# Reordering of the opening phase's weight, modulation and norm work, with a larger activation ring and a changed destination in the output-projection loop

A Trainium2 kernel in Tile, reviewed for correctness before it was run.

## The reference

~~~python
import jax, jax.numpy as jnp
from jax import lax
import numpy as np
D_MODEL = 2048
BATCH = 1
SEQ = 512
DEPTH = 1
EPS = 1e-6
N_MOD = 6
POOL_WINDOWS = (2, 4, 8, 16)
POOL_GROUPS = 4
POOL_WIDTH = D_MODEL
POOL_GDIM = POOL_WIDTH // POOL_GROUPS
RET_HEADS = 8
RET_DK = D_MODEL // RET_HEADS
RET_DV = 2 * RET_DK
RET_QK_WIDTH = RET_HEADS * RET_DK
RET_V_WIDTH = RET_HEADS * RET_DV
RET_CHUNK = 128
ROPE_BASE = 10000.0
SPLITS = (POOL_WIDTH, RET_QK_WIDTH, RET_QK_WIDTH, RET_V_WIDTH, RET_V_WIDTH, D_MODEL, D_MODEL)
IN_COLS = sum(SPLITS)
PEER_HEADS = 8
PEER_NKEYS = 128
PEER_N_EXPERTS = PEER_NKEYS * PEER_NKEYS
PEER_QDIM = 256
PEER_HALF = PEER_QDIM // 2
PEER_TOPK_HALF = 16
PEER_TOPK = 16
PEER_TOKEN_BLOCK = 128
kernel_name = 'hybrid_pool_retention_peer_adaln'
def rmsnorm(x, gain):
    xf = x.astype(jnp.float32)
    y = xf * lax.rsqrt(jnp.mean(xf * xf, axis=-1, keepdims=True) + EPS)
    return (y * gain.astype(jnp.float32)).astype(x.dtype)
def modulate(xn, shift, scale):
    return xn * (1 + scale[:, None, :]) + shift[:, None, :]
def head_layernorm(y, gain):
    B, S, H, dv = y.shape
    yf = y.astype(jnp.float32)
    mu = jnp.mean(yf, axis=-1, keepdims=True)
    var = jnp.mean(jnp.square(yf - mu), axis=-1, keepdims=True)
    yn = ((yf - mu) * lax.rsqrt(var + EPS)).reshape(B, S, H * dv)
    return (yn * gain.astype(jnp.float32)).astype(y.dtype)
def causal_window_mean(u, w):
    S = u.shape[1]
    cs = jnp.cumsum(u.astype(jnp.float32), axis=1)
    lag = jnp.pad(cs, ((0, 0), (w, 0), (0, 0)))[:, :S]
    count = jnp.minimum(jnp.arange(1, S + 1), w).astype(jnp.float32)
    return ((cs - lag) / count[None, :, None]).astype(u.dtype)
def pool_mixer(u, pool_w, pool_scale):
    B, S, _ = u.shape
    ug = u.reshape(B, S, POOL_GROUPS, POOL_GDIM)
    pooled = jnp.stack(
        [causal_window_mean(ug[:, :, g], w) - ug[:, :, g] for g, w in enumerate(POOL_WINDOWS)], axis=2)
    mixed = jnp.einsum('bsgc,gcd->bsgd', pooled, pool_w)
    return mixed.reshape(B, S, POOL_WIDTH) * pool_scale
def rotary(t, positions):
    dh = t.shape[-1]
    inv_freq = ROPE_BASE ** (-jnp.arange(0, dh, 2, dtype=jnp.float32) / dh)
    ang = positions.astype(jnp.float32)[..., None] * inv_freq
    cos = jnp.cos(ang)[:, :, None, :].astype(t.dtype)
    sin = jnp.sin(ang)[:, :, None, :].astype(t.dtype)
    t1, t2 = jnp.split(t, 2, axis=-1)
    return jnp.concatenate([t1 * cos - t2 * sin, t2 * cos + t1 * sin], axis=-1)
def retention(q, k, v):
    B, S, H, dk = q.shape
    dv = v.shape[-1]
    C = RET_CHUNK
    nC = S // C
    log_g = jnp.log(1.0 - 2.0 ** (-5.0 - jnp.arange(H, dtype=jnp.float32)))
    idx = jnp.arange(C, dtype=jnp.float32)
    diff = idx[:, None] - idx[None, :]
    decay_intra = jnp.where(diff[None] >= 0,
                            jnp.exp(jnp.maximum(diff, 0.0)[None] * log_g[:, None, None]), 0.0)
    q_dec = jnp.exp((idx + 1.0)[None, :] * log_g[:, None])
    k_dec = jnp.exp((C - 1.0 - idx)[None, :] * log_g[:, None])
    chunk_dec = jnp.exp(C * log_g)
    def to_chunks(t):
        return t.reshape(B, nC, C, H, t.shape[-1]).transpose(1, 0, 3, 2, 4)
    def step(state, inp):
        qi, ki, vi = inp
        scores = jnp.einsum('bhid,bhjd->bhij', qi, ki) * decay_intra
        inner = jnp.einsum('bhij,bhjv->bhiv', scores, vi)
        cross = jnp.einsum('bhid,bhdv->bhiv', qi * q_dec[None, :, :, None], state)
        new_state = state * chunk_dec[None, :, None, None] + jnp.einsum(
            'bhjd,bhjv->bhdv', ki * k_dec[None, :, :, None], vi)
        return new_state, inner + cross
    state0 = jnp.zeros((B, H, dk, dv), jnp.float32)
    _, out = lax.scan(step, state0, (to_chunks(q), to_chunks(k), to_chunks(v)))
    return out.transpose(1, 0, 3, 2, 4).reshape(B, S, H, dv).astype(v.dtype)
def peer_ffn(xn, w_query, sub_keys, expert_u, expert_v):
    B, S, D = xn.shape
    q = (xn @ w_query).reshape(B, S, PEER_HEADS, 2, PEER_HALF)
    s = jnp.einsum('bshpc,hpnc->bshpn', q, sub_keys)
    top_s, top_i = lax.top_k(s, PEER_TOPK_HALF)
    cand_s = (top_s[..., 0, :, None] + top_s[..., 1, None, :]).reshape(B, S, PEER_HEADS, -1)
    cand_e = (top_i[..., 0, :, None] * PEER_NKEYS + top_i[..., 1, None, :]).reshape(B, S, PEER_HEADS, -1)
    best_s, best_pos = lax.top_k(cand_s, PEER_TOPK)
    experts = jnp.take_along_axis(cand_e, best_pos, axis=-1)
    gates = jax.nn.softmax(best_s.astype(jnp.float32), axis=-1).astype(xn.dtype)
    T = B * S
    nb = T // PEER_TOKEN_BLOCK
    xt = xn.reshape(nb, PEER_TOKEN_BLOCK, D)
    et = experts.reshape(nb, PEER_TOKEN_BLOCK, PEER_HEADS * PEER_TOPK)
    gt = gates.reshape(nb, PEER_TOKEN_BLOCK, PEER_HEADS * PEER_TOPK)
    def block(args):
        xb, eb, gb = args
        u = expert_u[eb]
        v = expert_v[eb]
        act = jax.nn.gelu(jnp.einsum('td,tkd->tk', xb, u))
        return jnp.einsum('tk,tkd->td', gb * act, v)
    out = lax.map(block, (xt, et, gt))
    return out.reshape(B, S, D)
def setup_inputs(seed: int = 0) -> dict:
    key = jax.random.key(seed)
    ks = jax.random.split(key, 18)
    L = DEPTH
    D = D_MODEL
    def nrm(k, shape, scale):
        return jax.random.normal(k, shape, jnp.float32) * scale
    return {
        'x': nrm(ks[0], (BATCH, SEQ, D), 1.0),
        'c': nrm(ks[1], (BATCH, D), 1.0),
        'positions': jnp.broadcast_to(jnp.arange(SEQ, dtype=jnp.int32), (BATCH, SEQ)),
        'norm_mix_gain': 1.0 + nrm(ks[2], (L, D), 0.02),
        'w_ada': nrm(ks[3], (L, D, N_MOD * D), 0.5 * D ** -0.5),
        'b_ada': nrm(ks[4], (L, N_MOD * D), 0.02),
        'w_in': nrm(ks[5], (L, D, IN_COLS), D ** -0.5),
        'pool_w': nrm(ks[6], (L, POOL_GROUPS, POOL_GDIM, POOL_GDIM), POOL_GDIM ** -0.5),
        'pool_scale': 1.0 + nrm(ks[7], (L, POOL_WIDTH), 0.02),
        'ret_norm_gain': 1.0 + nrm(ks[8], (L, RET_V_WIDTH), 0.02),
        'w_branch_pool': nrm(ks[9], (L, POOL_WIDTH, D), POOL_WIDTH ** -0.5),
        'w_branch_ret': nrm(ks[10], (L, RET_V_WIDTH, D), RET_V_WIDTH ** -0.5),
        'w_out': nrm(ks[11], (L, D, D), D ** -0.5),
        'norm_ffn_gain': 1.0 + nrm(ks[12], (L, D), 0.02),
        'peer_w_query': nrm(ks[13], (L, D, PEER_HEADS * PEER_QDIM), D ** -0.5),
        'peer_sub_keys': nrm(ks[14], (L, PEER_HEADS, 2, PEER_NKEYS, PEER_HALF), PEER_HALF ** -0.5),
        'peer_u': nrm(ks[15], (L, PEER_N_EXPERTS, D), D ** -0.5),
        'peer_v': nrm(ks[16], (L, PEER_N_EXPERTS, D), PEER_HEADS ** -0.5),
        'final_norm_gain': 1.0 + nrm(ks[17], (D,), 0.02),
    }
def reference(x, c, positions, norm_mix_gain, w_ada, b_ada, w_in, pool_w, pool_scale, ret_norm_gain,
              w_branch_pool, w_branch_ret, w_out, norm_ffn_gain, peer_w_query, peer_sub_keys, peer_u, peer_v,
              final_norm_gain):
    B, S, _ = x.shape
    cond = jax.nn.silu(c)
    split_points = [int(p) for p in np.cumsum(SPLITS)[:-1]]
    for l in range(DEPTH):
        mod = cond @ w_ada[l] + b_ada[l]
        sh1, sc1, g1, sh2, sc2, g2 = jnp.split(mod, N_MOD, axis=-1)
        hn = modulate(rmsnorm(x, norm_mix_gain[l]), sh1, sc1)
        proj = hn @ w_in[l]
        u_pool, q, k, v, g_ret, a_pool, a_ret = jnp.split(proj, split_points, axis=-1)
        pool_out = pool_mixer(u_pool, pool_w[l], pool_scale[l])
        q = rotary(q.reshape(B, S, RET_HEADS, RET_DK), positions)
        k = rotary(k.reshape(B, S, RET_HEADS, RET_DK), positions) * (RET_DK ** -0.5)
        y = retention(q, k, v.reshape(B, S, RET_HEADS, RET_DV))
        ret_out = jax.nn.silu(g_ret) * head_layernorm(y, ret_norm_gain[l])
        merged = (jax.nn.sigmoid(a_pool) * (pool_out @ w_branch_pool[l])
                  + jax.nn.sigmoid(a_ret) * (ret_out @ w_branch_ret[l]))
        x = x + g1[:, None, :] * (merged @ w_out[l])
        fn = modulate(rmsnorm(x, norm_ffn_gain[l]), sh2, sc2)
        x = x + g2[:, None, :] * peer_ffn(fn, peer_w_query[l], peer_sub_keys[l], peer_u[l], peer_v[l])
    return rmsnorm(x, final_norm_gain)
_drawn_inputs = setup_inputs
def setup_inputs(seed=0):
    import zlib
    import numpy as np
    out = dict(_drawn_inputs(seed))
    spreads = {}
    factors = {'norm_mix_gain': 8.0,
     'b_ada': 3.012,
     'pool_scale': 28.539,
     'ret_norm_gain': 35.066,
     'norm_ffn_gain': 52.528,
     'final_norm_gain': 7.901}
    for name, (base, spread) in spreads.items():
        noise = np.random.default_rng([zlib.crc32(name.encode()), seed]).standard_normal(out[name].shape)
        drawn = base * np.exp(spread * noise) if base else spread * noise
        out[name] = __import__('jax').numpy.asarray(drawn.astype(out[name].dtype))
    for name, factor in factors.items():
        out[name] = (out[name] * factor).astype(out[name].dtype)
    return out
~~~

## The kernel before

This version passed the check below.

Parts that the change does not touch are left out, as marked.

~~~python
from contextlib import ExitStack
import numpy as np
import concourse.bass as bass
import concourse.tile as tile
from concourse import mybir
from concourse.masks import make_identity
FT = mybir.dt.float32
FR = mybir.dt.float32r
I32 = mybir.dt.int32
U32 = mybir.dt.uint32
AF = mybir.ActivationFunctionType
OP = mybir.AluOpType
AX = mybir.AxisListType
P = 128
T = 512
D = 2048
KT = D // P
TT = T // P
HEADS = 8
EPS = 1e-6
GC = 16
G = 8
NG = 128
ND = T - NG
GROUPS = (1, 3, 2, 0)
UP_ADA = (3, 3, 2, 2, 2, 2, 2, 0)
MIXES = (5, 11, 17, 23)
ADA_TURNS = {1: (0,), 2: (1,), 3: (2, 3), 4: (4,), 5: (5,), 6: (6, 7), 7: (8,), 8: (9,), 9: (10, 11), 10: (12,),
             11: (13,), 12: (14,), 13: (15,)}
MAGIC = 12582912.0
TWO_PI = 6.283185307179586476925
def _pieces(value, grids):
# ... lines 33 to 39 left out
class Mixer:
# ... lines 41 to 43 left out
    def pool(self, name, bufs=1, **kw):
        return self.ctx.enter_context(self.tc.tile_pool(name=name, bufs=bufs, **kw))
    def pools(self):
        self.ps = self.pool("ps", 8, space=bass.MemoryType.PSUM)
        self.dram = self.pool("dr", 1, space=bass.MemoryType.DRAM)
        self.const = self.pool("const", 1)
        self.raw = self.pool("raw", 3)
        self.wh = self.pool("wh", 3)
        self.wl = self.pool("wl", 3)
        self.ring_scope = ExitStack()
        self.ring = self.ring_scope.enter_context(self.tc.tile_pool(name="ring", bufs=36))
    def bank(self, cols=T):
        b = self.ps.tile([P, T], FT, name="bank")
        return b[:, :cols] if cols != T else b
    def split(self, src, h, l, eng=None):
        nc = self.nc
        nc.scalar.copy(out=h, in_=src)
        (eng or nc.vector).tensor_tensor(out=l, in0=src, in1=h.bitcast(FT), op=OP.subtract)
    def ring_pair(self, src, cols=T):
        h = self.ring.tile([P, T], FR, name="act")
        l = self.ring.tile([P, T], FR, name="act")
# ... lines 65 to 67 left out
    def mm3(self, out, w, x, start, stop):
        mm = self.nc.tensor.matmul
        mm(out, w[0], x[0], start=start, stop=False)
        mm(out, w[0], x[1], start=False, stop=False)
        mm(out, w[1], x[0], start=False, stop=stop)
    def stream(self, chunks):
        self.todo = list(chunks)
        self.loaded = []
        self.ready = []
        self.fill()
    ahead = 3
    low_engine = None
    low_turns = False
    converted = 1
    def fill(self):
        while self.todo and len(self.loaded) < self.ahead:
            src, consume, *pool = self.todo.pop(0)
            t = (pool[0] if pool else self.raw).tile([P, D], FT, name="rawc")
            dst = t if len(src.shape) == 2 else t.rearrange("p (e d) -> p e d", e=src.shape[1])
            self.nc.sync.dma_start(out=dst, in_=src)
            self.loaded.append([t, consume, 0])
    def consume(self):
        t, consume, _ = self.loaded.pop(0)
        consume(t)
        self.fill()
    def convert(self, eng=None, pair=None):
        while self.loaded and self.loaded[0][1] is not None:
            self.consume()
        if not self.loaded:
            return
        c = self.loaded[0]
        t, _, s = c
        h, l = (pair or self.next_pair)()
        if self.low_turns:
            self.low_engine = None if self.low_engine else self.nc.gpsimd
        self.split(t[:, s * 1024:(s + 1) * 1024], h, l, eng or self.low_engine)
        self.ready.append((h, l))
        c[2] += 1
        if c[2] == 2:
            self.loaded.pop(0)
            self.fill()
    extra_pair = None
    pairs_made = 0
    cycle = 4
    def pair_of(self, pool, other=None):
        return pool.tile([P, D // 2], FR, name="whc"), (other or pool).tile([P, D // 2], FR, name="wlc")
# ... lines 114 to 118 left out
    def half(self):
        if not self.ready:
            self.convert()
        r = self.ready.pop(0)
        while self.loaded and len(self.ready) < self.converted:
            self.convert()
        return r
    def gemm_t(self, x, chunks=1, n=T):
        out = self.bank(n)
        total = 16 * chunks
        for k in range(total):
            if k % 8 == 0:
                h, l = self.half()
            s = slice((k % 8) * P, (k % 8 + 1) * P)
            self.mm3(out, (h[:, s], l[:, s]), x[k], k == 0, k == total - 1)
            if k % 8 == 7:
                self.tick()
        return out
    due = ()
    def after(self, n, fn):
        self.due = list(self.due) + [[n, fn]]
    def tick(self):
# ... lines 141 to 148 left out
    def flush(self):
        while self.due:
            self.tick()
    def ada(self, j):
        nc = self.nc
        def consume(t):
            nc.vector.scalar_tensor_tensor(
                out=t, in0=t, scalar=1.0, in1=self.cond, op0=OP.mult, op1=OP.mult,
                accum_out=self.mod[:, j:j + 1])
        return (self.a["w_ada"][j], consume)
    def mod_done(self, part):
        s = slice(part * KT, (part + 1) * KT)
        m = self.nc.vector.tensor_tensor
        m(out=self.mod[:, s], in0=self.mod[:, s], in1=self.bada[:, s], op=OP.add)
    def square(self, total, x, first, tmp, eng=None):
# ... lines 164 to 167 left out
        q = tmp.tile([P, T], FT, name="sq")
        nc.scalar.activation(out=q, in_=x, func=AF.Square)
        (eng or nc.vector).tensor_tensor(out=total, in0=total, in1=q, op=OP.add)
    def warm_sqrt(self, after):
        t = self.const.tile([P, 1], FT, name="warm")
        self.nc.scalar.activation(out=t, in_=after, func=AF.Sqrt)
    def inv_rms(self, totals, pool, lo=0, hi=T):
        return self.spread(self.diagonals(self.token_rms(totals, pool, lo, hi), pool), lo)
    def token_rms(self, totals, pool, lo=0, hi=T):
        nc, n = self.nc, (hi - lo) // P
        ss = self.bank()
        for t in range(n):
            for i, x in enumerate(totals):
                nc.tensor.matmul(ss[:, t:t + 1], x[:, t * P:(t + 1) * P], self.ones[:, 0:1],
                                 start=i == 0, stop=i == len(totals) - 1)
        return self.newton(ss[:, :n], pool, 1.0 / D, [P, n], f"rm{lo}")
    def diagonals(self, r, pool):
        out = []
        for t in range(r.shape[1]):
            d = pool.tile([P, P], FT, name="diag", bufs=4)
            self.nc.vector.tensor_scalar(out=d, in0=self.ident, scalar1=r[:, t:t + 1], scalar2=None, op0=OP.mult)
            out.append(d)
        return out
    def spread(self, diagonals, lo=0):
        rb = self.bank()
        for t, d in enumerate(diagonals):
            self.nc.tensor.matmul(rb[:, lo + t * P:lo + (t + 1) * P], self.ones, d, start=True, stop=True)
        return rb
    def newton(self, ss, pool, scale, shape, name):
        nc = self.nc
        v = pool.tile(shape, FT, name=name + "v", bufs=1)
        r = pool.tile(shape, FT, name=name + "r", bufs=1)
        t = pool.tile(shape, FT, name=name + "t", bufs=1)
# ... lines 201 to 208 left out
    def constants(self):
        nc, a, c = self.nc, self.a, self.const
        self.ones = c.tile([P, P], FT, name="ones")
        nc.vector.memset(self.ones, 1.0)
        self.ident = c.tile([P, P], FT, name="ident")
        make_identity(nc, self.ident)
        self.iota = c.tile([P, P], FT, name="iota")
        nc.gpsimd.dma_start(out=self.iota, in_=a["iota"].to_broadcast([P, P]))
        self.mod = c.tile([P, 96], FT, name="mod")
        self.bada = c.tile([P, 96], FT, name="bada")
        self.gains = c.tile([P, 3, KT], FT, name="gains")
        self.rgain = c.tile([P, 32], FT, name="rgain")
        self.sc = c.tile([P, 2, KT], FT, name="sc")
        nc.scalar.dma_start(out=self.bada, in_=a["b_ada"])
        for i, n in enumerate(("norm_mix_gain", "pool_scale", "norm_ffn_gain")):
            (nc.gpsimd if i else nc.scalar).dma_start(out=self.gains[:, i, :], in_=a[n])
        nc.gpsimd.dma_start(out=self.rgain, in_=a["ret_norm_gain"])
    def condition(self, pool):
        self.cond = pool.tile([P, D], FT, name="cond")
        self.nc.sync.dma_start(out=self.cond, in_=self.a["c"].to_broadcast([P, D]))
        self.nc.scalar.activation(out=self.cond, in_=self.cond, func=AF.Silu)
    def scale_of(self, part, gain, slot, k=None):
        nc = self.nc
        s = slice(0, KT) if k is None else slice(k, k + 1)
        m = slice(part * KT + s.start, part * KT + s.stop)
        out = self.sc[:, slot, s]
        nc.vector.scalar_tensor_tensor(out=out, in0=self.mod[:, m], scalar=1.0, in1=self.gains[:, gain, s],
                                       op0=OP.add, op1=OP.mult)
    def start(self):
        nc, a = self.nc, self.a
        stt, tt = nc.vector.scalar_tensor_tensor, nc.vector.tensor_tensor
        self.u = self.dram.tile([KT, P, T], FT, name="u")
        self.rd = self.dram.tile([P, T], FT, name="rd")
        with ExitStack() as cs:
            tp = lambda n, b=1: cs.enter_context(self.tc.tile_pool(name=n, bufs=b))
            p1, cp, tmp, ap = tp("st1"), tp("cp"), tp("st2", 2), tp("st3", 3)
            with self.tc.manual_schedule():
                x = [p1.tile([P, 4, T], FT, name=f"x{i}") for i in range(4)]
                xk = [x[k // 4][:, k % 4, :] for k in range(KT)]
                def load(i):
                    nc.sync.dma_start(out=x[i], in_=a["x"][:, 4 * i:4 * i + 4, :])
                self.cond = cp.tile([P, D], FT, name="cond")
                nc.sync.dma_start(out=self.cond, in_=a["c"].to_broadcast([P, D]))
                nc.scalar.activation(out=self.cond, in_=self.cond, func=AF.Silu)
                load(0)
                one = cp.tile([P, KT], FT, name="one")
                nc.vector.tensor_scalar(out=one, in0=self.bada[:, KT:2 * KT], scalar1=1.0, scalar2=None, op0=OP.add)
                seq = []
                for k in range(KT):
                    seq.append((*self.ada(KT + k), ap))
                    if k % 2 == 0:
                        seq.append((a["w_up0"][k // 2], None))
                self.ahead = 5
                self.stream(seq + self.main_chunks(ap))
                load(1)
                banks = [self.bank() for _ in range(8)]
                self.hn, raws, scaled = [], [], []
                def weights():
                    t, consume, _ = self.loaded.pop(0)
                    assert consume is None
                    raws.extend([(t, 0), (t, 1)])
                    self.fill()
                def convert():
                    t, i = raws.pop(0)
# ... lines 273 to 275 left out
                def scale_in():
                    k = len(scaled)
                    self.consume()
                    o = self.sc[:, 0, k:k + 1]
                    stt(out=o, in0=self.mod[:, KT + k:KT + k + 1], scalar=one[:, k:k + 1],
                        in1=self.gains[:, 0, k:k + 1], op0=OP.add, op1=OP.mult)
                    scaled.append(o)
                def scale(k):
                    h = self.ring.tile([P, T], FR, name="act")
                    l = self.ring.tile([P, T], FR, name="act")
                    nc.scalar.mul(out=h, in_=xk[k], mul=scaled[k])
                    stt(out=l, in0=xk[k], scalar=scaled[k], in1=h.bitcast(FT), op0=OP.mult, op1=OP.subtract)
                    self.hn.append((h, l))
                scale_in()
                weights()
                pair = convert()
                scale(0)
                scale_in()
                for k in range(KT):
                    wh, wl = pair
                    if k + 1 < KT:
# ... lines 297 to 300 left out
                        if k + 2 < KT:
                            scale_in()
                    else:
                        self.convert()
                    for n in range(8):
                        s = slice(n * P, (n + 1) * P)
                        self.mm3(banks[n], (wh[:, s], wl[:, s]), self.hn[k], k == 0, k == KT - 1)
                    if k in (1, 4):
                        load(2 + k // 4)
                def evacuate(i, bank):
                    u = tmp.tile([P, T], FT, name="u")
                    nc.scalar.copy(out=u, in_=bank)
                    nc.gpsimd.dma_start(out=self.u[i], in_=u)
                total = cp.tile([P, T], FT, name="total")
                r = cp.tile([P, T], FT, name="r")
                found = []
                def spread():
                    nc.scalar.copy(out=r, in_=self.spread(found[1]))
                    nc.gpsimd.dma_start(out=self.rd, in_=r)
                def over_rms(k):
                    tt(out=xk[k], in0=xk[k], in1=r, op=OP.mult)
                evacuate(0, banks[0])
                evacuate(1, banks[1])
                for i in range(2, 8):
                    self.after(i // 2, lambda i=i: evacuate(i, banks[i]))
                for k in range(KT):
                    self.after(1 + k // 3, lambda k=k: self.square(total, xk[k], k == 0, tmp))
                self.after(6, lambda: self.warm_sqrt(self.ones[:, 0:1]))
                self.after(7, lambda: found.append(self.token_rms([total], cp)))
                self.after(8, lambda: found.append(self.diagonals(found[0], cp)))
                self.after(9, spread)
                for k in range(KT):
                    self.after(10 + k // 3, lambda k=k: over_rms(k))
                for n in range(8):
                    b = self.gemm_t(self.hn)
                    self.after(1, lambda b=b, n=n: evacuate(8 + n, b))
                assert len(self.ready) == 1 and len(self.loaded) > 1
                m = self.mod[:, :KT]
                tt(out=m, in0=m, in1=self.bada[:, :KT], op=OP.add)
                def shift(k):
                    if k % 4 == 0:
                        shift.z = ap.tile([P, 4, T], FT, name="rawc")
                    z = shift.z[:, k % 4, :]
                    h, l = self.hn[k]
                    nc.scalar.activation(out=z, in_=xk[k], func=AF.Identity, bias=self.mod[:, k:k + 1],
                                         scale=self.sc[:, 0, k:k + 1])
                    nc.vector.tensor_copy(out=h, in_=z)
                    tt(out=l, in0=z, in1=h.bitcast(FT), op=OP.subtract)
                a0 = self.ready.pop(0)
                t0 = self.loaded.pop(0)[0]
                t1 = self.loaded.pop(0)[0]
                raws[:] = [(t1, 0), (t0, 1), (t1, 1)]
                shift(0)
                shift(1)
                self.tick()
                b0 = convert()
                shift(2)
                shift(3)
                a1 = convert()
                for k in range(4, KT):
                    shift(k)
                self.fill()
                out = [self.bank(), self.bank()]
                def step(i, hf, kk, w):
                    k = hf * 8 + kk
                    s = slice(kk * P, (kk + 1) * P)
                    self.mm3(out[i], (w[0][:, s], w[1][:, s]), self.hn[k], k == 0, k == KT - 1)
                for kk in range(8):
                    step(0, 0, kk, a0)
                    step(1, 0, kk, b0)
                b1 = convert()
                for kk in range(4):
                    step(0, 1, kk, a1)
                for kk in range(4):
                    step(0, 1, 4 + kk, a1)
# ... lines 376 to 382 left out
    def rotary_tables(self, tmp):
        nc, a = self.nc, self.a
        ts, stt = nc.vector.tensor_scalar, nc.vector.scalar_tensor_tensor
        self.cos = self.trig.tile([P, T], FT, name="cos")
        self.sin = self.trig.tile([P, T], FT, name="sin")
        invf = self.const.tile([P, 1], FT, name="invf")
        nc.gpsimd.dma_start(out=invf, in_=a["inv_freq"])
        pos = tmp.tile([P, T], I32, name="rp2")
        nc.gpsimd.dma_start(out=pos, in_=a["positions"].to_broadcast([P, T]))
        yield
        c = _pieces(TWO_PI, (4, 11, 18))
        kk = _pieces(float(65536 - 10430 * np.longdouble("6.283185307179586476925286766559")), (4, 11, 18))
        r, h, n = self.sin, self.cos, tmp.tile([P, T], FT, name="rp1")
# ... lines 396 to 404 left out
        yield
        stt(out=n, in0=h, scalar=sum(kk), in1=r, op0=OP.mult, op1=OP.add)
        yield
        ts(out=n, in0=n, scalar1=1.0 / TWO_PI, scalar2=MAGIC, op0=OP.mult, op1=OP.add)
# ... lines 409 to 431 left out
    def main_chunks(self, pool):
        a = self.a
        first = []
        for i, n in enumerate(UP_ADA):
            first.append((a["w_up1"][i], None))
            first += [(*self.ada(k), pool) for k in range(sum(UP_ADA[:i]), sum(UP_ADA[:i + 1]))]
        seq = []
        for h in range(HEADS):
            seq += [a["w_q"][2 * h], a["w_q"][2 * h + 1], a["w_k"][2 * h], a["w_k"][2 * h + 1]]
            seq += [a["w_v"][4 * h + c] for c in range(4)]
            seq += [a["w_g"][4 * h + c] for c in range(4)]
        for i in range(2 * KT):
            seq.append(a["w_ap"][i] if i < KT else a["w_ar"][i - KT])
            if i in MIXES:
                seq.append(a["pool_w"][GROUPS[MIXES.index(i)]])
        seq = first + [(s, None) for s in seq]
        tail = []
        for part, w in ((2, a["w_bp"]), (3, a["w_br"][:KT]), (4, a["w_br"][KT:]), (5, a["w_o"])):
            for i in range(KT):
                tail.append((w[i], None))
                tail += [self.ada(part * KT + k) for k in ADA_TURNS.get(i, ())]
        for i in range(KT):
            tail.append((a["w_qy"][i], None))
        tail += [(a["ut"][e], None) for e in range(P)]
        for g in range(P // G):
            for q in range(4):
                for e in (g * G, g * G + 4):
                    src = a["v"][e * P:(e + 4) * P, q * T:(q + 1) * T]
                    tail.append((src.rearrange("(e p) d -> p e d", p=P), None))
        return seq + tail
    def pool_branch(self, cs):
        nc, a = self.nc, self.a
        self.mixed = self.dram.tile([KT, P, T], FT, name="mixed")
        PAD = 16
        tp = lambda n, b: cs.enter_context(self.tc.tile_pool(name=n, bufs=b))
        up, pk, ob, cp = tp("pu", 4), tp("pk", 8), tp("po", 2), tp("pc", 1)
        cnt = cp.tile([P, 4, PAD], FT, name="cnt")
        nc.gpsimd.dma_start(out=cnt, in_=a["inv_count"].to_broadcast([P, 4, PAD]))
        r = cp.tile([P, T], FT, name="r")
        nc.gpsimd.dma_start(out=r, in_=self.rd)
        pooled = [[] for _ in GROUPS]
        tt = nc.vector.tensor_tensor
        def window(turn, i):
            g = GROUPS[turn]
            raw = ob.tile([P, T], FT, name="raw")
            nc.gpsimd.dma_start(out=raw, in_=self.u[4 * turn + i])
            u = up.tile([P, PAD + T], FT, name="u")
            nc.vector.memset(u[:, :PAD], 0.0)
            tt(out=u[:, PAD:], in0=raw, in1=r, op=OP.mult)
            s = u
            for lvl in range(g + 1):
                w = 1 << lvl
                s2 = up.tile([P, PAD + T], FT, name="u")
# ... lines 485 to 488 left out
            q = ob.tile([P, T], FT, name="pq")
# ... lines 490 to 494 left out
            h = pk.tile([P, T], FR, name="ph")
            l = pk.tile([P, T], FR, name="pl")
            self.split(q, h, l)
            pooled[turn].append((h, l))
        def mix(turn):
            banks = [self.bank() for _ in range(4)]
            for hf in (0, 1):
                h, l = self.half()
# ... lines 503 to 507 left out
            for n in range(4):
                o = ob.tile([P, T], FT, name="pm")
                j = 4 * GROUPS[turn] + n
                nc.scalar.mul(out=o, in_=banks[n], mul=self.gains[:, 1, j:j + 1])
                nc.gpsimd.dma_start(out=self.mixed[j], in_=o)
        return window, mix
    def rope(self, b0, b1, hl, tmp):
        nc = self.nc
        tt = nc.vector.tensor_tensor
        for i, (x, y, op) in enumerate(((b0, b1, OP.subtract), (b1, b0, OP.add))):
            s = tmp.tile([P, T], FT, name="rp1")
            t = tmp.tile([P, T], FT, name="rp2")
# ... lines 520 to 523 left out
    def retention(self):
        nc, a = self.nc, self.a
        self.ret = self.dram.tile([32, P, T], FT, name="ret")
        with ExitStack() as cs:
            tp = lambda n, b=1: cs.enter_context(self.tc.tile_pool(name=n, bufs=b))
# ... lines 529 to 531 left out
            OFF = [0, 512, 896, 1152]
# ... lines 533 to 535 left out
            for h in range(HEADS):
                dec = dp.tile([P, T], FT, name="dec")
                nc.gpsimd.dma_start(out=dec, in_=a["decay"][h])
                q = [(qk.tile([P, T], FR, name=f"qh{i}"), qk.tile([P, T], FR, name=f"ql{i}")) for i in (0, 1)]
                k = [(qk.tile([P, T], FR, name=f"kh{i}"), qk.tile([P, T], FR, name=f"kl{i}")) for i in (0, 1)]
# ... lines 541 to 544 left out
                vh = [vp.tile([P, T], FR, name=f"vh{t}") for t in range(TT)]
                vl = [vp.tile([P, T], FR, name=f"vl{t}") for t in range(TT)]
# ... lines 547 to 558 left out
                sh = sd.tile([P, 1280], FR, name="sh")
                sl = sd.tile([P, 1280], FR, name="sl")
                for j in range(TT):
# ... lines 562 to 567 left out
                    s = tmp.tile([P, T], FT, name="rp1")
# ... lines 569 to 572 left out
                for i in range(4):
                    b = self.gemm_t(self.hn)
                    g = gp.tile([P, T], FT, name=f"g{i}")
# ... lines 576 to 578 left out
                mv = sm.tile([P, TT, 2], FT, name="mv")
                for i in range(TT):
                    b = self.bank()
                    for j in range(i + 1):
                        s = slice(OFF[j] + (i - j) * P, OFF[j] + (i - j + 1) * P)
                        self.mm3(b, (sh[:, s], sl[:, s]), (vh[j], vl[j]), j == 0, j == i)
                    st = sm.tile([P, 6], FT, name="st")
# ... lines 586 to 590 left out
                for i in range(TT):
                    y = yp.tile([P, T], FT, name="yn")
# ... lines 593 to 595 left out
                def finish(h=h, yn=yn, gs=gs):
                    for d in range(4):
                        b = self.bank()
                        for i in range(TT):
                            nc.tensor.transpose(out=b[:, i * P:(i + 1) * P], in_=yn[i][:, d * P:(d + 1) * P], identity=self.ident)
                        o = op.tile([P, T], FT, name="ro")
                        j = 4 * h + d
                        nc.vector.scalar_tensor_tensor(out=o, in0=b, scalar=self.rgain[:, j:j + 1], in1=gs[d],
                                                       op0=OP.mult, op1=OP.mult)
                        nc.gpsimd.dma_start(out=self.ret[j], in_=o)
                pend = finish
            self.first_gate = self.gemm_t(self.hn)
            pend()
    def load_pairs(self, src, pool):
        out = []
        for k in range(KT):
            t = pool.tile([P, T], FT, name="ld", bufs=6)
            self.nc.gpsimd.dma_start(out=t, in_=src[k])
            out.append(self.ring_pair(t))
        return out
    def branches(self):
        nc, a = self.nc, self.a
        tt = nc.vector.tensor_tensor
        self.sig = self.dram.tile([2 * KT, P, T], FT, name="sig")
        self.x2 = self.dram.tile([KT, P, T], FT, name="x2")
        self.mix_scope = ExitStack()
        tp = lambda n, b=1: self.mix_scope.enter_context(self.tc.tile_pool(name=n, bufs=b, side='right'))
        cp, tmp = tp("cd"), tp("bt", 2)
        self.condition(cp)
        with ExitStack() as cs:
            window, mix = self.pool_branch(cs)
            work = [(t, i) for t in range(4) for i in range(4)]
            for j in range(2 * KT):
                if work and j % 6 < 4:
                    window(*work.pop(0))
                b = self.gemm_t(self.hn) if j else self.first_gate
                s = tmp.tile([P, T], FT, name="sg")
                nc.scalar.activation(out=s, in_=b, func=AF.Sigmoid)
                nc.gpsimd.dma_start(out=self.sig[j], in_=s)
                if j in MIXES:
                    mix(MIXES.index(j))
        mp, ld = tp("mg"), tp("ld", 4)
        m = [mp.tile([P, T], FT, name=f"m{i}") for i in range(KT)]
        for src, part in ((self.mixed, 0), (self.ret[0:KT], 1), (self.ret[KT:2 * KT], 2)):
            x = self.load_pairs(src, ld)
            for n in range(KT):
                s = ld.tile([P, T], FT, name="sgl")
                nc.gpsimd.dma_start(out=s, in_=self.sig[n + (KT if part else 0)])
                b = self.gemm_t(x)
                if part == 0:
                    tt(out=m[n], in0=b, in1=s, op=OP.mult)
                else:
                    tt(out=s, in0=b, in1=s, op=OP.mult)
                    tt(out=m[n], in0=m[n], in1=s, op=OP.add)
# ... lines 650 to 653 left out
        total = tmp.tile([P, T], FT, name="total", bufs=1)
        for n in range(KT):
            xt = ld.tile([P, T], FT, name="sgl")
            nc.gpsimd.dma_start(out=xt, in_=a["x"][:, n, :])
            b = self.gemm_t(x)
            nc.vector.scalar_tensor_tensor(out=m[n], in0=b, scalar=self.mod[:, 2 * KT + n:2 * KT + n + 1], in1=xt,
                                           op0=OP.mult, op1=OP.add)
            nc.gpsimd.dma_start(out=self.x2[n], in_=m[n])
            self.square(total, m[n], n == 0, tmp)
            if n == 12:
                self.warm_sqrt(total[:, 0:1])
            nc.scalar.mul(out=m[n], in_=m[n], mul=self.sc[:, 1, n:n + 1])
        self.mixed_out = m, total, tmp
    def feed(self):
        nc, tc = self.nc, self.tc
        m, total, tmp = self.mixed_out
        r = tmp.tile([P, T], FT, name="r", bufs=1)
        self.mod_done(5)
        self.g2row = self.dram.tile([1, D], FT, name="g2row")
        nc.scalar.dma_start(out=self.g2row.rearrange("o (k p) -> p (o k)", p=P), in_=self.mod[:, 5 * KT:6 * KT])
        self.ring_scope.close()
        self.convert(nc.gpsimd)
        rb = self.inv_rms([total], tmp)
        self.fn_scope = ExitStack()
        fp = self.fn_scope.enter_context(tc.tile_pool(name="fn", bufs=1, reuse_waits="tile"))
        self.fn = []
        self.extra_scope = ExitStack()
        extra = self.extra_scope.enter_context(tc.tile_pool(name="xw", bufs=1, reuse_waits="tile"))
        def unit(k):
            if k % 3 == 1:
                nc.gpsimd.tensor_tensor(out=m[k], in0=m[k], in1=r, op=OP.mult)
            else:
                nc.vector.tensor_tensor(out=m[k], in0=m[k], in1=r if k else rb, op=OP.mult)
            if k == 0:
                nc.scalar.copy(out=r, in_=rb)
        unit(0)
        for k in range(KT):
            h = fp.tile([P, T], FR, name=f"fh{k}")
            l = fp.tile([P, T], FR, name=f"fl{k}")
            sh = self.mod[:, 3 * KT + k:3 * KT + k + 1]
            nc.scalar.activation(out=h, in_=m[k], func=AF.Identity, bias=sh, scale=1.0)
            if k + 1 < KT:
# ... lines 696 to 698 left out
            if k == 2:
                self.convert(nc.gpsimd)
            if k == 7:
                self.convert(nc.gpsimd, lambda: self.pair_of(extra))
        self.mix_scope.close()
    def query(self):
        nc, a, tc = self.nc, self.a, self.tc
        self.top_scope = ExitStack()
        fourth = self.top_scope.enter_context(tc.tile_pool(name="w4", bufs=1, reuse_waits="tile", side="right"))
        self.extra_pair = lambda: self.pair_of(fourth)
        tp = self.top_scope.enter_context(tc.tile_pool(name="top", bufs=1, reuse_waits="tile", side="right"))
        self.tv = [tp.tile([P, KT, 16], FT, name=f"tv{t}") for t in range(TT)]
        self.ti = [tp.tile([P, KT, 16], U32, name=f"ti{t}") for t in range(TT)]
        with ExitStack() as cs:
            kp = cs.enter_context(tc.tile_pool(name="kp", bufs=1, reuse_waits="tile"))
            qp = cs.enter_context(tc.tile_pool(name="qp", bufs=2, reuse_waits="tile"))
            first = self.gemm_two(self.fn)
            self.converted = 2
            keys = kp.tile([P, D], FT, name="keys")
            nc.scalar.dma_start(out=keys, in_=a["sub_keys"])
            ident = kp.tile([P, P], FR, name="identr")
            nc.scalar.copy(out=ident, in_=self.ident)
            self.fnat = self.dram.tile([P, D], FT, name="fnatd")
            def scores(j, q):
                sb = self.bank()
                for t in range(TT):
                    ts = slice(t * P, (t + 1) * P)
                    nc.tensor.matmul(sb[:, ts], q[:, ts], keys[:, j * P:(j + 1) * P], start=True, stop=True)
                def select(t):
                    rest = qp.tile([P, P], FT, name="rest")
                    self.top16(sb[:, t * P:(t + 1) * P], rest, self.tv[t][:, j, :], self.ti[t][:, j, :])
                for t in range(TT):
                    self.after(1 + t // 2, lambda t=t: select(t))
            def natural(k):
                b = self.bank(P)
                for i in (0, 1):
                    nc.tensor.matmul(b, self.fn[k][i][:, ND:], ident, start=i == 0, stop=i == 1)
                o = qp.tile([P, P], FT, name="fno")
                nc.scalar.copy(out=o, in_=b)
                nc.scalar.dma_start(out=self.fnat[:, k * P:(k + 1) * P], in_=o)
            def keep(j, b):
                q = qp.tile([P, T], FT, name="q")
                nc.scalar.copy(out=q, in_=b)
                self.after(1, lambda: scores(j, q))
            for j in range(KT):
                b = first[j] if j < 2 else self.gemm_t(self.fn)
                keep(j, b)
                natural(j)
# ... lines 747 to 774 left out
    def route(self, t, pool):
        nc = self.nc
        H = 8
        tt = nc.vector.tensor_tensor
        mk = lambda shape, dt, name: pool.tile(shape, dt, name=name)
# ... lines 780 to 825 left out
    def scatter_gates(self, t, i1, i2, gate, tp, oh, gp):
# ... lines 827 to 831 left out
        tr = tp.tile([P, 4, P], FT, name="tr")
        gh = tp.tile([P, P], FR, name="gh")
        gl = tp.tile([P, P], FT, name="gl")
# ... lines 835 to 839 left out
        for q in range(P // 4 + 2):
            for bank, n in summed:
                r = n * 2 % GC
                if r == 0:
                    gs = gp.tile([P, P, GC], FT, name="gsc")
# ... lines 845 to 860 left out
            if q < P // 4:
                for u in range(4):
                    n = q * 4 + u
                    x = oh.tile([P, 2, P], FR, name="ohx")
                    y = oh.tile([P, P], FR, name="ohy")
                    d = oh.tile([P, P], FT, name="ohd", bufs=2)
# ... lines 867 to 875 left out
    def gather(self, src, pool, name, k):
        t = pool.tile([P, D], FT, name=name)
# ... lines 878 to 880 left out
    def experts_in(self):
        nc, a, tc = self.nc, self.a, self.tc
        self.ga = self.dram.tile([64, P, 2, ND], FT, name="ga")
        self.gd = self.dram.tile([ND // GC, P, P * GC], FT, name="gd")
        self.coef = self.const.tile([P, P], FT, name="coef")
        self.eidx = self.const.tile([P, P], I32, name="eidx")
        with ExitStack() as left:
            right = self.top_scope
            lp = lambda n, b=1: left.enter_context(tc.tile_pool(name=n, bufs=b, reuse_waits="tile"))
            rp_ = lambda n, b=1: right.enter_context(tc.tile_pool(name=n, bufs=b, reuse_waits="tile", side="right"))
            ap, up, gg = lp("ap", 2), lp("up", 3), lp("gg")
            rp, trp, oh, gp = rp_("rp"), rp_("trp"), rp_("oh", 7), rp_("gp")
            act = gg.tile([P, P], FT, name="act")
            gate = gg.tile([P, P], FT, name="ggate")
            fnat = gg.tile([P, D], FT, name="fnat")
# ... lines 896 to 898 left out
            def routes():
                i1, i2, g = yield from self.route(TT - 1, rp)
                ef = gg.tile([P, P], FT, name="ef")
# ... lines 902 to 929 left out
            R, S, U = routes(), scatters(), gathers()
# ... lines 931 to 954 left out
            for e in range(P):
                if e % 2 == 0:
                    o = ap.tile([P, 2, ND], FT, name="gao")
# ... lines 958 to 965 left out
    def open_out(self):
        self.out_scope = ExitStack()
        tp = lambda n, b=1: self.out_scope.enter_context(self.tc.tile_pool(name=n, bufs=b, reuse_waits="tile", side="right"))
# ... lines 969 to 972 left out
    def load_group(self):
# ... lines 974 to 977 left out
        gt = self.gl.tile([P, ND // GC, G, GC], FT, name="gt")
        nc.sync.dma_start(out=gt, in_=self.gd.rearrange("c p (i t) -> p c i t", t=GC)[:, :, g * G:(g + 1) * G, :])
        for q in range(G // 2):
            at = self.ld.tile([P, 2, ND], FT, name="at")
# ... lines 982 to 990 left out
    def experts_out(self):
        nc, a, tc = self.nc, self.a, self.tc
        NT, NGR = ND // P, P // G
        with ExitStack() as cs:
            tp = lambda n, b=1: cs.enter_context(tc.tile_pool(name=n, bufs=b, reuse_waits="tile"))
            pp, ac, vp, more = tp("pp", 2), tp("ac"), tp("vp", 3), tp("w5", 2)
            self.extra_pair, self.cycle, self.converted = lambda: self.pair_of(more), 5, 2
            acc = [ac.tile([P, D], FT, name=f"acc{t}") for t in range(NT)]
            accg = ac.tile([P, D], FT, name="accg")
# ... lines 1000 to 1015 left out
            def halves(n):
                for _ in range(n):
                    if self.gated:
                        i = len(pairs) % G
                        h = pp.tile([P, ND], FR, name=f"ph{i}")
                        l = pp.tile([P, ND], FR, name=f"pl{i}")
# ... lines 1022 to 1024 left out
            def load(q):
                xt = vp.tile([P, 4, T], FT, name="vrow")
                nc.sync.dma_start(out=xt, in_=self.x2[4 * q:4 * q + 4].rearrange("k p t -> p k t"))
                xs.append(xt)
            def load_lines():
                g = self.gl.tile([P, ND // GC, G, GC], FT, name="gt").rearrange("p a b c -> p (a b c)")[:, :D]
                nc.sync.dma_start(out=g, in_=self.g2row.to_broadcast([P, D]))
                for q in range(4):
                    w = self.ld.tile([P, 2, ND], FT, name="at").rearrange("p a b -> p (a b)")[:, :T]
                    nc.sync.dma_start(out=w, in_=a["final_row"][:, cut(q)].to_broadcast([P, T]))
                    lines[q] = g[:, cut(q)], w
            ss = ac.tile([P, TT, 4], FT, name="ssq")
            tiles = acc + [accg]
            cut = lambda q: slice(q * T, (q + 1) * T)
            def squares(t, q):
                j = ac.tile([P, T], FT, name="junk")
# ... lines 1041 to 1055 left out
            def finish(t, q, bank):
                o = acc[t][:, cut(q)]
                m = ac.tile([P, T], FT, name="last")
# ... lines 1059 to 1065 left out
            def put(t):
                s = ac.tile([P, 1], FT, name=f"s{t}")
# ... lines 1068 to 1211 left out
def kernel(**inputs):
# ... lines 1213 to 1217 left out
    for name, v in arrays.items():
        a[name] = nc.dram_tensor(f"in_{name}_dram", v.shape, mybir.dt.from_np(v.dtype), kind="ExternalInput").ap()
    a["out"] = nc.dram_tensor("out_0_dram", (T, D), FT, kind="ExternalOutput").ap()
# ... lines 1221 to 1227 left out
~~~

## The change

The change shortens the opening phase. The first weight chunk and first slice of x arrive in smaller DMAs, three shift-modulation chunks move into the first eight-bank GEMM, and six sums of squares start there too, so the RMS factor is ready earlier. The shifted activations are produced in two batches around the first query matmuls, with the rounding copies shared between ScalarE and VectorE. The ring gains two slots, the later modulation chunks are respaced, and the output-projection loop builds the residual in the loaded x tile, so scaling into `m[n]` no longer waits for the store.

~~~diff
--- before.py
+++ after.py
@@ -22,12 +22,13 @@
 G = 8
 NG = 128
 ND = T - NG
 GROUPS = (1, 3, 2, 0)
-UP_ADA = (3, 3, 2, 2, 2, 2, 2, 0)
+EARLY_ADA = 3
+UP_ADA = (2, 2, 2, 2, 2, 2, 1, 0)
 MIXES = (5, 11, 17, 23)
-ADA_TURNS = {1: (0,), 2: (1,), 3: (2, 3), 4: (4,), 5: (5,), 6: (6, 7), 7: (8,), 8: (9,), 9: (10, 11), 10: (12,),
-             11: (13,), 12: (14,), 13: (15,)}
+ADA_TURNS = {2: (0,), 3: (1,), 4: (2,), 5: (3, 4), 6: (5,), 7: (6, 7), 8: (8,), 9: (9, 10), 10: (11,), 11: (12,),
+             12: (13, 14), 13: (15,)}
 MAGIC = 12582912.0
 TWO_PI = 6.283185307179586476925
 def _pieces(value, grids):
     out = []
@@ -50,9 +51,9 @@
         self.raw = self.pool("raw", 3)
         self.wh = self.pool("wh", 3)
         self.wl = self.pool("wl", 3)
         self.ring_scope = ExitStack()
-        self.ring = self.ring_scope.enter_context(self.tc.tile_pool(name="ring", bufs=36))
+        self.ring = self.ring_scope.enter_context(self.tc.tile_pool(name="ring", bufs=38))
     def bank(self, cols=T):
         b = self.ps.tile([P, T], FT, name="bank")
         return b[:, :cols] if cols != T else b
     def split(self, src, h, l, eng=None):
@@ -72,8 +73,19 @@
         mm(out, w[1], x[0], start=False, stop=stop)
     def stream(self, chunks):
         self.todo = list(chunks)
         self.loaded = []
+        self.ready = []
+        self.fill()
+    def begin(self, chunks, *between):
+        (s0, c0, p0), (s1, c1), *self.todo = chunks
+        t0, t1 = p0.tile([P, D], FT, name="rawc"), self.raw.tile([P, D], FT, name="rawc")
+        self.nc.sync.dma_start(out=t0, in_=s0)
+        between[0]()
+        self.nc.sync.dma_start(out=t1[:, :D // 2], in_=s1[:, :D // 2])
+        between[1]()
+        self.nc.sync.dma_start(out=t1[:, D // 2:], in_=s1[:, D // 2:])
+        self.loaded = [[t0, c0, 0], [t1, c1, 0]]
         self.ready = []
         self.fill()
     ahead = 3
     low_engine = None
@@ -244,23 +256,25 @@
             p1, cp, tmp, ap = tp("st1"), tp("cp"), tp("st2", 2), tp("st3", 3)
             with self.tc.manual_schedule():
                 x = [p1.tile([P, 4, T], FT, name=f"x{i}") for i in range(4)]
                 xk = [x[k // 4][:, k % 4, :] for k in range(KT)]
-                def load(i):
-                    nc.sync.dma_start(out=x[i], in_=a["x"][:, 4 * i:4 * i + 4, :])
+                def load(i, lo=0, hi=4):
+                    nc.sync.dma_start(out=x[i][:, lo:hi, :], in_=a["x"][:, 4 * i + lo:4 * i + hi, :])
                 self.cond = cp.tile([P, D], FT, name="cond")
                 nc.sync.dma_start(out=self.cond, in_=a["c"].to_broadcast([P, D]))
                 nc.scalar.activation(out=self.cond, in_=self.cond, func=AF.Silu)
-                load(0)
                 one = cp.tile([P, KT], FT, name="one")
                 nc.vector.tensor_scalar(out=one, in0=self.bada[:, KT:2 * KT], scalar1=1.0, scalar2=None, op0=OP.add)
                 seq = []
                 for k in range(KT):
                     seq.append((*self.ada(KT + k), ap))
+                    if k == KT - 2:
+                        seq.append((*self.ada(0), ap))
                     if k % 2 == 0:
                         seq.append((a["w_up0"][k // 2], None))
+                seq += [(*self.ada(k), ap) for k in range(1, EARLY_ADA)]
                 self.ahead = 5
-                self.stream(seq + self.main_chunks(ap))
+                self.begin(seq + self.main_chunks(ap), lambda: load(0, 0, 1), lambda: load(0, 1, 4))
                 load(1)
                 banks = [self.bank() for _ in range(8)]
                 self.hn, raws, scaled = [], [], []
                 def weights():
@@ -285,8 +299,10 @@
                     l = self.ring.tile([P, T], FR, name="act")
                     nc.scalar.mul(out=h, in_=xk[k], mul=scaled[k])
                     stt(out=l, in0=xk[k], scalar=scaled[k], in1=h.bitcast(FT), op0=OP.mult, op1=OP.subtract)
                     self.hn.append((h, l))
+                total = cp.tile([P, T], FT, name="total")
+                squared = lambda k: range(2 * (k - 13), 2 * (k - 12)) if k > 12 else ()
                 scale_in()
                 weights()
                 pair = convert()
                 scale(0)
@@ -301,8 +317,12 @@
                         if k + 2 < KT:
                             scale_in()
                     else:
                         self.convert()
+                    if k in (12, 14):
+                        self.consume()
+                    for i in squared(k):
+                        self.square(total, xk[i], i == 0, tmp)
                     for n in range(8):
                         s = slice(n * P, (n + 1) * P)
                         self.mm3(banks[n], (wh[:, s], wl[:, s]), self.hn[k], k == 0, k == KT - 1)
                     if k in (1, 4):
@@ -310,9 +330,8 @@
                 def evacuate(i, bank):
                     u = tmp.tile([P, T], FT, name="u")
                     nc.scalar.copy(out=u, in_=bank)
                     nc.gpsimd.dma_start(out=self.u[i], in_=u)
-                total = cp.tile([P, T], FT, name="total")
                 r = cp.tile([P, T], FT, name="r")
                 found = []
                 def spread():
                     nc.scalar.copy(out=r, in_=self.spread(found[1]))
@@ -322,16 +341,16 @@
                 evacuate(0, banks[0])
                 evacuate(1, banks[1])
                 for i in range(2, 8):
                     self.after(i // 2, lambda i=i: evacuate(i, banks[i]))
+                for k in range(6, KT):
+                    self.after(1 + (k - 6) // 3, lambda k=k: self.square(total, xk[k], False, tmp))
+                self.after(4, lambda: self.warm_sqrt(self.ones[:, 0:1]))
+                self.after(5, lambda: found.append(self.token_rms([total], cp)))
+                self.after(6, lambda: found.append(self.diagonals(found[0], cp)))
+                self.after(7, spread)
                 for k in range(KT):
-                    self.after(1 + k // 3, lambda k=k: self.square(total, xk[k], k == 0, tmp))
-                self.after(6, lambda: self.warm_sqrt(self.ones[:, 0:1]))
-                self.after(7, lambda: found.append(self.token_rms([total], cp)))
-                self.after(8, lambda: found.append(self.diagonals(found[0], cp)))
-                self.after(9, spread)
-                for k in range(KT):
-                    self.after(10 + k // 3, lambda k=k: over_rms(k))
+                    self.after(8 + k // 2, lambda k=k: over_rms(k))
                 for n in range(8):
                     b = self.gemm_t(self.hn)
                     self.after(1, lambda b=b, n=n: evacuate(8 + n, b))
                 assert len(self.ready) == 1 and len(self.loaded) > 1
@@ -343,9 +362,12 @@
                     z = shift.z[:, k % 4, :]
                     h, l = self.hn[k]
                     nc.scalar.activation(out=z, in_=xk[k], func=AF.Identity, bias=self.mod[:, k:k + 1],
                                          scale=self.sc[:, 0, k:k + 1])
-                    nc.vector.tensor_copy(out=h, in_=z)
+                    if k % 2:
+                        nc.scalar.copy(out=h, in_=z)
+                    else:
+                        nc.vector.tensor_copy(out=h, in_=z)
                     tt(out=l, in0=z, in1=h.bitcast(FT), op=OP.subtract)
                 a0 = self.ready.pop(0)
                 t0 = self.loaded.pop(0)[0]
                 t1 = self.loaded.pop(0)[0]
@@ -356,20 +378,22 @@
                 b0 = convert()
                 shift(2)
                 shift(3)
                 a1 = convert()
-                for k in range(4, KT):
+                out = [self.bank(), self.bank()]
+                for k in range(4, 11):
                     shift(k)
-                self.fill()
-                out = [self.bank(), self.bank()]
                 def step(i, hf, kk, w):
                     k = hf * 8 + kk
                     s = slice(kk * P, (kk + 1) * P)
                     self.mm3(out[i], (w[0][:, s], w[1][:, s]), self.hn[k], k == 0, k == KT - 1)
                 for kk in range(8):
                     step(0, 0, kk, a0)
                     step(1, 0, kk, b0)
                 b1 = convert()
+                for k in range(11, KT):
+                    shift(k)
+                self.fill()
                 for kk in range(4):
                     step(0, 1, kk, a1)
                 for kk in range(4):
                     step(0, 1, 4 + kk, a1)
@@ -433,9 +457,10 @@
         a = self.a
         first = []
         for i, n in enumerate(UP_ADA):
             first.append((a["w_up1"][i], None))
-            first += [(*self.ada(k), pool) for k in range(sum(UP_ADA[:i]), sum(UP_ADA[:i + 1]))]
+            lo = EARLY_ADA + sum(UP_ADA[:i])
+            first += [(*self.ada(k), pool) for k in range(lo, lo + n)]
         seq = []
         for h in range(HEADS):
             seq += [a["w_q"][2 * h], a["w_q"][2 * h + 1], a["w_k"][2 * h], a["w_k"][2 * h + 1]]
             seq += [a["w_v"][4 * h + c] for c in range(4)]
@@ -655,15 +680,15 @@
         for n in range(KT):
             xt = ld.tile([P, T], FT, name="sgl")
             nc.gpsimd.dma_start(out=xt, in_=a["x"][:, n, :])
             b = self.gemm_t(x)
-            nc.vector.scalar_tensor_tensor(out=m[n], in0=b, scalar=self.mod[:, 2 * KT + n:2 * KT + n + 1], in1=xt,
+            nc.vector.scalar_tensor_tensor(out=xt, in0=b, scalar=self.mod[:, 2 * KT + n:2 * KT + n + 1], in1=xt,
                                            op0=OP.mult, op1=OP.add)
-            nc.gpsimd.dma_start(out=self.x2[n], in_=m[n])
-            self.square(total, m[n], n == 0, tmp)
+            nc.gpsimd.dma_start(out=self.x2[n], in_=xt)
+            self.square(total, xt, n == 0, tmp)
             if n == 12:
                 self.warm_sqrt(total[:, 0:1])
-            nc.scalar.mul(out=m[n], in_=m[n], mul=self.sc[:, 1, n:n + 1])
+            nc.scalar.mul(out=m[n], in_=xt, mul=self.sc[:, 1, n:n + 1])
         self.mixed_out = m, total, tmp
     def feed(self):
         nc, tc = self.nc, self.tc
         m, total, tmp = self.mixed_out
~~~

## The check

The check is the build for the chip, then a run in the instruction-level simulator with its race detector on. The run must end, and the outputs must be finite and agree with the reference within bounds. The ways it can end:

A. it passes
B. a data race: two accesses to the same memory (SBUF, PSUM or DRAM) that nothing orders, a PSUM bank conflict among them
C. a semaphore race: a wait that different increments can meet, or an increment or clear that is not ordered with a wait and can change what the wait sees
D. deadlock or hang: instructions wait on each other for ever, whether the build finds the cycle, the simulator stops, or the run times out
E. NaN or inf turns up in an output or on the way
F. wrong values: finite, but they differ from the reference by more than the check allows
G. a read of memory that was never written or still holds another tile's data, or an access out of bounds
H. the build refuses the kernel: no space, an operand or instruction that the hardware rules do not allow, or a check of the builder such as low-precision accumulation
I. the chip stops the program with an error

## The review, before the run

**Chunk order against its consumers.** This is where a slip would be fatal. The new stream runs … A29, A30, A0, U7, A31, A1, A2, V0, A3, A4, V1 … (A = `ada`, U = `w_up0`, V = `w_up1`).
- Trip k=12 consumes A30 in `scale_in`. The added `self.consume()` then finds A0.
- Trip 13 must take U7 through `weights()`, then A31.
- Trip 14 has no `scale_in`; its added consume takes A1.
- Trip 15 calls `self.convert()`, whose while loop consumes A2 and then splits V0's first half.

The assertion in `weights()` holds throughout. `EARLY_ADA + sum(UP_ADA)` = 3 + 13 = 16, so shift columns 0..15 are each written once. A15 is consumed in the seventh `gemm_t`, before `bada` is added. The assertion `len(self.ready) == 1` still holds, with the first half of Q0 ready.

**Slots for `rawc`.** `ahead = 5` over three `ap` slots can put four A tiles in the window. The old order already did that (A17, A18, A19, A20). In the new stretch A2's DMA waits for A0, A3's for A31 and A4's for A1. Each awaited consume needs only DMAs earlier on the sync queue. The raw pool holds at most U7, V0 and V1, which is three. No cycle found.

**`begin`.** The first two tuples have three and two fields, as the unpacking expects. The two half-writes cover all of `t1`, and `load(0, 0, 1)` plus `load(0, 1, 4)` cover `x[0]`. Both precede their readers.

**Sum of squares.** `squared` gives 0–1, 2–3 and 4–5 on trips 13–15; the `after` list adds 6..15 by tick 4. `first` is true only for i=0, and `total` is now allocated before the loop. `token_rms`, `diagonals` and `spread` sit at ticks 5, 6 and 7. `over_rms` runs at ticks 8..15, and eight GEMMs give 16 ticks, so every `xk` is normalised before `shift`.

**PSUM.** Six banks are live after two evacuations. The first GEMM makes seven, and the count falls through tick 3, so the earlier `ss` and `rb` banks fit. Allocating `out` before `shift(4)` is harmless because a slot is taken at first write.

**Split shift.** The first step loop reads `hn[0..7]`, and shifts 0..10 precede it. `b1` waits for a weight pair to be freed by those matmuls, which need nothing from shifts 11..15. The latter precede every visible step with `hf` = 1. The fourth `z` tile reuses the first one's slot, whose users are all earlier. The ScalarE copy into float32r is the operation `split` already uses.

**Output projection.** `xt` is loaded, overwritten by the fused op, then read by the store, the square and the multiply. Tile orders these accesses and holds the `sgl` slot until all finish. `m[n]` receives the same scaled value as before, and `x2` the same unscaled residual.

**`ADA_TURNS`.** It lists 0..15 once each and still ends at turn 13, so every part is consumed before the next weight phase. Part 5 is finished before `mod_done(5)`.

**SBUF space, the least trusted place.** The ring grows by 4,096 bytes per partition to 77,824.
- Raw, wh and wl take 49,152; constants about 3.8K.
- `start` holds 32,768 of x, about 14.4K in `cp`, 8,192 in st2 and 24,576 in st3.
- The sum is about 210.9K bytes. The Trainium skill's SBUF page gives roughly 208 KiB usable, which is 212,992, so about 2 KB remains.
- The pool branch comes to about 209.3K and the projection phase to about 206.7K.
- Retention's pool sizes are not fully shown. Its visible tiles suggest 78–80K against about 82K available, which should fit but is not proved.

After `ring_scope.close()`, `fn` plus `xw` need 72 KiB, less than the old ring area.

**Numerics.** The accumulation order of squares is unchanged; only the engine of some rounding copies differs.

Chances: A 86%, B 1%, C 1%, D 4%, E 0.5%, F 1.5%, G 1%, H 4.5%, I 0.5%.

Forecast: A

## The result

The version passed the check. It also gave the right result on a Trainium2 chip.

## An earlier try

An earlier version of this change was refused by the build:

~~~text
ValueError: Not enough space for pool "st3" with 24 kb per partition, max_allocated=0 in MemoryType.SB. There was 21.9375 kb per partition left
  Pool allocated at kernel.py:255
  line 1247, in kernel: build(tc, a)
  line 1176, in build: with ExitStack() as ctx:
~~~

From that version to this one:

~~~diff
--- before.py
+++ after.py
@@ -46,19 +46,19 @@
         return self.ctx.enter_context(self.tc.tile_pool(name=name, bufs=bufs, **kw))
     def pools(self):
         self.ps = self.pool("ps", 8, space=bass.MemoryType.PSUM)
         self.dram = self.pool("dr", 1, space=bass.MemoryType.DRAM)
         self.const = self.pool("const", 1)
         self.raw = self.pool("raw", 3)
         self.wh = self.pool("wh", 3)
         self.wl = self.pool("wl", 3)
         self.ring_scope = ExitStack()
-        self.ring = self.ring_scope.enter_context(self.tc.tile_pool(name="ring", bufs=40))
+        self.ring = self.ring_scope.enter_context(self.tc.tile_pool(name="ring", bufs=38))
     def bank(self, cols=T):
         b = self.ps.tile([P, T], FT, name="bank")
         return b[:, :cols] if cols != T else b
     def split(self, src, h, l, eng=None):
         nc = self.nc
         nc.scalar.copy(out=h, in_=src)
         (eng or nc.vector).tensor_tensor(out=l, in0=src, in1=h.bitcast(FT), op=OP.subtract)
     def ring_pair(self, src, cols=T):
         h = self.ring.tile([P, T], FR, name="act")
~~~

## Which parts matter

Each of these was run through the same check:

- the change without its part at lines 372 to 665 (from `for kk in range(4):`) of the kernel before: read memory that it had not written, or went out of bounds ("RuntimeError: Attempt to read data for sbuf tensor mod_84 (id: 9) accessed memory that's partially uninitialized")

## Why

**Modulation columns.** The opening GEMM consumes shift columns 0, 1 and 2. `main_chunks` must supply the rest, and `lo = EARLY_ADA + sum(UP_ADA[:i])` does it. The new `UP_ADA` sums to 13, so it covers columns 3..15.

The run with lines 372 to 665 left at their old form bears on this place. There the range starts at `sum(UP_ADA[:i])`, so it writes columns 0..12. Columns 0..2 are written twice and 13..15 never. The first instruction to read those columns is `tt(out=m, in0=m, in1=self.bada[:, :KT], op=OP.add)`, where `m` is `self.mod[:, :KT]`. The reported error names `mod_84` as "partially uninitialized", which fits 13 written columns out of 16. The message gives no line, so this reading is an inference. That run also dropped `shift(11)` to `shift(15)`, the moved `self.fill()` and the output-projection edit, and none of these was tested alone.

**Chunk order.** The stream near the join is A30, A0, U7, A31, A1, A2, V0, with A for `ada`, U for `w_up0` and V for `w_up1`. Trip 12 consumes A30 in `scale_in()` and A0 through `if k in (12, 14): self.consume()`, which leaves U7 in front for trip 13. Trip 14 takes A1. On trip 15 `self.convert()` consumes A2 before it splits V0. Placing the first extra consume one trip later would put A0 in front of `weights()` and trip `assert consume is None` (not run).

**Norm factor.** The trips 13, 14 and 15 square slices 0..5. Slices 6..15 follow on ticks 1 to 4, `token_rms` on 5, `diagonals` on 6 and `spread` on 7. The last `over_rms` falls on tick 8 + 15 // 2 = 15. Eight calls of `gemm_t` give 16 ticks, so every `xk[k]` is normalised before `shift(0)`. A spacing of `8 + k` would need tick 23 and let `shift` read slices not yet normalised, giving wrong values (not run).

**Split shift.** The `range(8)` loop reads `hn[0..7]`, and shifts 0..10 come before it in program order. Shifts 11..15 come before the first printed step with `hf` equal to 1. Tile orders each rewrite of `hn` against the earlier matmuls that read it.

**Output projection.** The fused op writes `xt`, which the store, the square and `nc.scalar.mul(out=m[n], in_=xt, ...)` then read. Tile tracks these accesses and holds the `sgl` slot until all have finished. `x2` and `m[n]` get the same values as before.

**SBUF space.** The earlier try decides this. With 40 ring slots, `st3` needed 24 KB and 21.9375 KB was left. A slot of `[P, T]` in a 4-byte type takes 2 KB per partition, so 38 slots leave 25.9375 KB, and 1.9375 KB after `st3`. By the same sum 39 slots would leave 23.9375 KB and be refused by 0.0625 KB (not run).

**Not settled.** No run isolates the added consumes, the tick numbers, `begin` or the split shift. They rest on the code and on the passing run. The evidence does not show whether 37 or 36 ring slots would also pass.

## On a chip

The version also gave the right result on a Trainium2 chip, which agrees with the check; nothing shown there points to a fault, and how many runs or inputs that rests on is not printed. Whether the reordering saves time there rests on nothing shown, since no timing is printed.

## The review in hindsight

The forecast was right, and two steps carried it. One was the trip-by-trip account of the chunk queue from trip 12 to trip 15. The other was the SBUF sum, "about 210.9K bytes" with "about 2 KB" remaining. The refusal of the 40-slot version implies 1.9375 KB left with 38 slots, so the sum was close, and calling space the least trusted place was sound.

There is one small gap. The claim that "shift columns 0..15 are each written once" was argued from the total of 16, with the start at column 3 shown only by "A3, A4" in the listed stream. The total alone does not say which columns the later chunks write. The line that does, `lo = EARLY_ADA + sum(UP_ADA[:i])`, was not quoted, and it lies in the part whose removal made a run read a partly unwritten `mod`.

## What to carry to other kernels

When part of a series of loads moves to an earlier phase, check the starting index of what remains as well as the total. Here, with the later part of the change left out, the old start leaves columns 13..15 unwritten, and that run stopped on a partly unwritten `mod`. When a pool grows, add up every pool open at the tightest point in bytes per partition: 40 ring slots were refused and 38 fit with less than one slot to spare.
